# Re-ordering of weight splits, attention output scaling and the first expert gather on the Vector and Scalar queues

A Trainium2 kernel in raw Bass, reviewed for correctness before it was run.

## The reference

~~~python
import jax, jax.numpy as jnp
from jax import lax
import numpy as np
D_MODEL = 1024
BATCH = 1
SEQ = 256
DEPTH = 2
GRID_W = 64
N_FOURIER_GROUPS = 4
FOURIER_GROUP_DIM = D_MODEL // N_FOURIER_GROUPS
N_HEADS = 16
HEAD_DIM = D_MODEL // N_HEADS
WIN_H_MAX = 8
WIN_W = 16
D_FF_DENSE = 2816
N_EXPERTS = 8
TOP_K = 2
D_FF_EXPERT = 3584
MOE_BLOCK = 256
RMS_EPS = 1e-6
N_EVEN = (DEPTH + 1) // 2
N_ODD = DEPTH // 2
kernel_name = "hybrid_fnet_natten_moe_encoder"
def rms_norm(x, g):
    xf = x.astype(jnp.float32)
    y = xf * lax.rsqrt(jnp.mean(xf * xf, axis=-1, keepdims=True) + RMS_EPS)
    return (y * g.astype(jnp.float32)).astype(x.dtype)
def fourier_mixer(h, w_in, w_out):
    B, S, D = h.shape
    u = (h @ w_in).reshape(B, S, N_FOURIER_GROUPS, FOURIER_GROUP_DIM)
    f = jnp.fft.fft2(u.astype(jnp.float32), axes=(1, 3), norm="ortho").real
    return f.astype(h.dtype).reshape(B, S, D) @ w_out
def neighbourhood_attention(h, w_qkv, rpb, w_o):
    B, S, D = h.shape
    rows = S // GRID_W
    kh = min(WIN_H_MAX, rows)
    qkv = (h @ w_qkv).reshape(B, rows, GRID_W, 3, N_HEADS, HEAD_DIM)
    q = qkv[:, :, :, 0] * (HEAD_DIM ** -0.5)
    k = qkv[:, :, :, 1]
    v = qkv[:, :, :, 2]
    r = jnp.arange(rows)
    row_start = jnp.clip(r - kh // 2, 0, rows - kh)
    c = jnp.arange(GRID_W)
    col_start = jnp.clip(c - WIN_W // 2, 0, GRID_W - WIN_W)
    col_idx = col_start[:, None] + jnp.arange(WIN_W)[None, :]
    dr = row_start[:, None] + jnp.arange(kh)[None, :] - r[:, None] + (WIN_H_MAX - 1)
    dc = col_idx - c[:, None] + (WIN_W - 1)
    bias = rpb[:, dr[:, None, :, None], dc[None, :, None, :]]
    bias = jnp.moveaxis(bias, 1, 0).astype(jnp.float32)
    def row_block(args):
        q_r, s, b_r = args
        k_rows = lax.dynamic_slice_in_dim(k, s, kh, axis=1)
        v_rows = lax.dynamic_slice_in_dim(v, s, kh, axis=1)
        k_g = k_rows[:, :, col_idx]
        v_g = v_rows[:, :, col_idx]
        sc = jnp.einsum('bwhd,bawkhd->bhwak', q_r, k_g).astype(jnp.float32) + b_r[None]
        p = jax.nn.softmax(sc.reshape(B, N_HEADS, GRID_W, kh * WIN_W), axis=-1)
        p = p.reshape(sc.shape).astype(v.dtype)
        return jnp.einsum('bhwak,bawkhd->bwhd', p, v_g)
    out = lax.map(row_block, (jnp.moveaxis(q, 1, 0), row_start, bias))
    out = jnp.moveaxis(out, 0, 1).reshape(B, S, D)
    return out @ w_o
def swiglu(h, w_gate, w_up, w_down):
    return (jax.nn.silu(h @ w_gate) * (h @ w_up)) @ w_down
def moe_swiglu(h, w_router, b_router, w_gate, w_up, w_down):
    B, S, D = h.shape
    t = h.reshape(-1, D)
    T = t.shape[0]
    TK = T * TOP_K
    logits = (t @ w_router).astype(jnp.float32) + b_router.astype(jnp.float32)
    top_val, top_idx = lax.top_k(logits, TOP_K)
    gates = jax.nn.softmax(top_val, axis=-1)
    flat_e = top_idx.reshape(-1)
    flat_tok = jnp.arange(TK, dtype=jnp.int32) // TOP_K
    order = jnp.argsort(flat_e)
    e_sorted = flat_e[order]
    tok_sorted = flat_tok[order]
    g_sorted = gates.reshape(-1)[order]
    counts = jnp.bincount(flat_e, length=N_EXPERTS)
    padded = (counts + MOE_BLOCK - 1) // MOE_BLOCK * MOE_BLOCK
    start = jnp.cumsum(counts) - counts
    pend = jnp.cumsum(padded)
    pstart = pend - padded
    dest = pstart[e_sorted] + jnp.arange(TK) - start[e_sorted]
    n_blocks = -(-(TK + N_EXPERTS * (MOE_BLOCK - 1)) // MOE_BLOCK)
    row_tok = jnp.zeros((n_blocks * MOE_BLOCK,), jnp.int32).at[dest].set(tok_sorted)
    block_expert = jnp.minimum(
        jnp.searchsorted(pend, jnp.arange(n_blocks) * MOE_BLOCK, side='right'), N_EXPERTS - 1)
    xs = t[row_tok].reshape(n_blocks, MOE_BLOCK, D)
    def expert_block(args):
        xb, e = args
        return (jax.nn.silu(xb @ w_gate[e]) * (xb @ w_up[e])) @ w_down[e]
    ys = lax.map(expert_block, (xs, block_expert)).reshape(-1, D)
    y = ys[dest] * g_sorted[:, None].astype(h.dtype)
    out = jnp.zeros((T, D), h.dtype).at[tok_sorted].add(y)
    return out.reshape(B, S, D)
def setup_inputs(seed: int = 0) -> dict:
    key = jax.random.key(seed)
    ks = jax.random.split(key, 20)
    def w(k, shape, fan_in):
        return jax.random.normal(k, shape, jnp.float32) * (fan_in ** -0.5)
    return {
        "x": jax.random.normal(ks[0], (BATCH, SEQ, D_MODEL), jnp.float32),
        "norm_mix": 1.0 + 0.02 * jax.random.normal(ks[1], (DEPTH, D_MODEL), jnp.float32),
        "norm_ffn": 1.0 + 0.02 * jax.random.normal(ks[2], (DEPTH, D_MODEL), jnp.float32),
        "fourier_w_in": w(ks[3], (N_EVEN, D_MODEL, D_MODEL), D_MODEL),
        "fourier_w_out": w(ks[4], (N_EVEN, D_MODEL, D_MODEL), D_MODEL),
        "nat_w_qkv": w(ks[5], (N_ODD, D_MODEL, 3 * D_MODEL), D_MODEL),
        "nat_rpb": 0.1 * jax.random.normal(ks[6], (N_ODD, N_HEADS, 2 * WIN_H_MAX - 1, 2 * WIN_W - 1), jnp.float32),
        "nat_w_o": w(ks[7], (N_ODD, D_MODEL, D_MODEL), D_MODEL),
        "ffn_w_gate": w(ks[8], (N_EVEN, D_MODEL, D_FF_DENSE), D_MODEL),
        "ffn_w_up": w(ks[9], (N_EVEN, D_MODEL, D_FF_DENSE), D_MODEL),
        "ffn_w_down": w(ks[10], (N_EVEN, D_FF_DENSE, D_MODEL), D_FF_DENSE),
        "router_w": w(ks[11], (N_ODD, D_MODEL, N_EXPERTS), D_MODEL),
        "router_b": 0.01 * jax.random.normal(ks[12], (N_ODD, N_EXPERTS), jnp.float32),
        "expert_w_gate": w(ks[13], (N_ODD, N_EXPERTS, D_MODEL, D_FF_EXPERT), D_MODEL),
        "expert_w_up": w(ks[14], (N_ODD, N_EXPERTS, D_MODEL, D_FF_EXPERT), D_MODEL),
        "expert_w_down": w(ks[15], (N_ODD, N_EXPERTS, D_FF_EXPERT, D_MODEL), D_FF_EXPERT),
        "final_norm": 1.0 + 0.02 * jax.random.normal(ks[16], (D_MODEL,), jnp.float32),
    }
def reference(x, norm_mix, norm_ffn, fourier_w_in, fourier_w_out, nat_w_qkv, nat_rpb, nat_w_o,
              ffn_w_gate, ffn_w_up, ffn_w_down, router_w, router_b,
              expert_w_gate, expert_w_up, expert_w_down, final_norm):
    h = x
    for i in range(DEPTH):
        j = i // 2
        hn = rms_norm(h, norm_mix[i])
        if i % 2 == 0:
            mix = fourier_mixer(hn, fourier_w_in[j], fourier_w_out[j])
        else:
            mix = neighbourhood_attention(hn, nat_w_qkv[j], nat_rpb[j], nat_w_o[j])
        h = h + mix
        hn = rms_norm(h, norm_ffn[i])
        if i % 2 == 0:
            ff = swiglu(hn, ffn_w_gate[j], ffn_w_up[j], ffn_w_down[j])
        else:
            ff = moe_swiglu(hn, router_w[j], router_b[j], expert_w_gate[j], expert_w_up[j], expert_w_down[j])
        h = h + ff
    return rms_norm(h, final_norm)
_drawn_inputs = setup_inputs
def setup_inputs(seed=0):
    import zlib
    import numpy as np
    out = dict(_drawn_inputs(seed))
    spreads = {}
    factors = {'router_b': 4.34, 'final_norm': 2.865}
    for name, (base, spread) in spreads.items():
        noise = np.random.default_rng([zlib.crc32(name.encode()), seed]).standard_normal(out[name].shape)
        drawn = base * np.exp(spread * noise) if base else spread * noise
        out[name] = __import__('jax').numpy.asarray(drawn.astype(out[name].dtype))
    for name, factor in factors.items():
        out[name] = (out[name] * factor).astype(out[name].dtype)
    return out
~~~

## The kernel before

This version passed the check below.

Parts that the change does not touch are left out, as marked.

~~~python
import concourse.bass as bass
from concourse import mybir
from contextlib import ExitStack
import numpy as np
P = 128
D = 1024
S = 256
NB = S // P
KD = D // P
GRID = 64
ROWS = S // GRID
WIN_W = 16
WIN_H_MAX = 8
HEADS = 16
HD = D // HEADS
GROUP = 256
FF = 2816
FFE = 3584
NE = 8
EPS = 1e-6
BANK = 512
PIECE = 2048
RAW = 7
SPLIT = 3
KH = PIECE // BANK
KROW = PIECE // D
RPB_W = 2 * WIN_W - 1
SHIFTS = 2 * ROWS - 2
BIAS_STEPS = 4
SLIDE = 2 * GRID - 1
MASKED = -1e30
# ... lines 32 to 62 left out
STEPS = FFE // BANK
# ... lines 64 to 71 left out
PT = 4
EXPERT, AT = expert_pieces()
PER_EXPERT = len(EXPERT)
# ... lines 75 to 81 left out
def trunk(nc, x, norm_mix, norm_ffn, w_in, w_out, w_qkv, w_o, ffg, ffu, ffd, router_w, router_b,
          ewg, ewu, ewd, final_norm, gains_c, slide_c, dft_c, mask_c, ident_c, before_c, count_c, out):
    f32, f32r, bf16, i32 = mybir.dt.float32, mybir.dt.float32r, mybir.dt.bfloat16, mybir.dt.int32
    ALU, ACT, AX = mybir.AluOpType, mybir.ActivationFunctionType, mybir.AxisListType
# ... lines 86 to 89 left out
    def sb(name, shape, dt=f32):
        return nc.alloc_sbuf_tensor(name, shape, dt)
# ... lines 92 to 142 left out
    bank = {n: nc.alloc_psum_tensor(f"bank_{n}", [P, BANK], f32) for n in ("G0", "G1", "U0", "U1", "Y0", "Y1", "T0", "T1")}
    G, U, Y, T = ([bank[f"{n}0"], bank[f"{n}1"]] for n in "GUYT")
    TY = [T[0], T[1], Y[0], Y[1]]
    OTS = [G[0], G[1], U[0], Y[0]]
# ... lines 147 to 150 left out
    def sem(name):
        return nc.alloc_semaphore(name)
# ... lines 153 to 169 left out
    logitT_done, before_done, hnr_hi, hnr_lo, rw_hi_done, rw_lo_done, ones_done, logit_psum, gap_done, ratio_done, used_done, rank_psum, flag_done, dve_chain = (sem(n) for n in (
        "logitT_done", "before_done", "hnr_hi", "hnr_lo", "rw_hi_done", "rw_lo_done", "ones_done", "logit_psum", "gap_done", "ratio_done", "used_done", "rank_psum", "flag_done", "dve_chain"))
    e_xg_act, e_xg_dve, e_xT, e_silu, e_hid, e_hidT, e_hidT_hi, e_hidT_lo, e_selT, e_selT_copy, e_sel, e_gather, e_xhi, e_xlo, e_yhi, e_ylo, e_scatter, e_added = (
        sem("e_" + n) for n in ("xg_act", "xg_dve", "xT", "silu", "hid", "hidT", "hidT_hi", "hidT_lo", "selT", "selT_copy",
                                "sel", "gather", "xhi", "xlo", "yhi", "ylo", "scatter", "added"))
    e_y, moe_done, fin_gain, fin_act, fin_dve = (sem(n) for n in ("e_y", "moe_done", "fin_gain", "fin_act", "fin_dve"))
    W0 = at["wo"][0][0]
    DC = len(widths)
    EXPERTS = {0: (0, NE), 1: (NE, 2 * NE)}
# ... lines 179 to 184 left out
    STREAM = [TY, TY, TY, OTS]
    PARTS = PIECE // BANK
    FIRST_PART = 5
    OB = [U, Y]
    QK = layout([(f"qk{i}{b}", [P, BANK], f32) for i in range(2) for b in range(NB)], hidT_start)
    QK = [[QK[f"qk{i}{b}"] for b in range(NB)] for i in range(2)]
    OT = [U[0], Y[0], G[0], G[1]]
    WO = [[U[0], Y[0]], T]
# ... lines 193 to 202 left out
    def _(sp):
# ... lines 204 to 227 left out
        for b in range(NB):
            sp.wait_ge((fin_act, fin_dve)[b], 1)
            sp.dma_start(out[0, P * b:P * (b + 1), :], hn[:, b, :]).then_inc(s_out, 16)
        sp.wait_ge(s_out, 16 * NB)
    @block.gpsimd
    def _(pool):
# ... lines 234 to 239 left out
        for i in range(3):
            rstds(i)
        pool.wait_ge(a_pv, HEADS)
        for n, g in enumerate((norm_ffn[1:2, :], final_norm.rearrange("(a n) -> a n", a=1))):
            pool.dma_start(mo["gain"][:, n], g.partition_broadcast(P).rearrange("p a n -> p (a n)")).then_inc(s_gain, 16)
        pool.dma_start(mo["rw"][:], router_w[0].rearrange("(k p) n -> p k n", p=P)).then_inc(s_rout, 16)
        pool.dma_start(mo["rb"][:], router_b[0:1, :].partition_broadcast(P).rearrange("p a n -> p (a n)")).then_inc(s_rout, 16)
        pool.dma_start(mo["before"][:], before_c).then_inc(s_rout, 16)
        pool.dma_start(mo["count"][:], count_c).then_inc(s_rout, 16)
        nc.gpsimd.memset(mo["ones"][:], 1.0).then_inc(ones_done, 1)
        nc.gpsimd.memset(mo["slot"][:], -1.0).then_inc(ones_done, 1)
        pool.wait_ge(s_gain, 32)
        for c in range(2):
            pool.wait_ge(h_half, 4 + c + 1)
            cs = slice(BANK * c, BANK * (c + 1))
            nc.gpsimd.tensor_tensor(hn[:, :, cs], h[:, :, cs], mo["gain"][:, 0:1, cs].to_broadcast([P, NB, BANK]),
                                    ALU.mult).then_inc(hn_done, 1)
        rstds(3)
        rstds(4)
    @block.scalar
    def _(act):
        made = [0]
        def split_hi(j, E):
# ... lines 263 to 267 left out
            nc.scalar.activation(w_hi[w][:], raw[s][:], ACT.Copy).then_inc(hi_made, 1)
        def split_part(j, part):
            s, w, cs = slot_of(j, None, RAW), slot_of(j, None, SPLIT), slice(BANK * part, BANK * (part + 1))
            if part == 0:
                act.wait_ge(raw_in[s], 16 * (j // RAW + 1))
                act.wait_ge(piece_used, piece(j, None, SPLIT))
            last = nc.scalar.activation(w_hi[w][:, cs], raw[s][:, cs], ACT.Copy)
            if part < PARTS - 1:
                last.then_inc(part_made, 1)
            else:
                last.then_inc(hi_made, 1)
# ... lines 279 to 284 left out
        def squares(i):
# ... lines 286 to 288 left out
            for b in range(NB):
                terms = mo["hn_hi"] if i >= 3 else hn
                nc.scalar.activation(terms[:, b], h[:, b], ACT.Square, accum_out=sumsq[:, i, b:b + 1]).then_inc(sq_done, 1)
        def stream_hi(i, half):
# ... lines 293 to 333 left out
        def load_bias(step):
            half, rows = step // 2, HEADS * SHIFTS // 2
            r0 = rows * (step % 2)
            src = slide_c[half, r0:r0 + rows, 0:GRID]
            src = bass.AP(src.tensor, src.offset, [[1, GRID], [SLIDE, rows], [1, GRID]])
            act.dma_start(bias_raw[GRID * half:GRID * (half + 1), r0:r0 + rows], src).then_inc(s_bias[step], 16)
        def dense_hidden_hi(c, blocks=range(NB)):
# ... lines 341 to 376 left out
        for c in range(5):
            split_past(at["qkv"][c][-1])
            projected(act, qkv_psum, c, at["qkv"][c], 0)
            if 2 <= c < 4:
                act.wait_ge(qkT_psum, 2 * (c - 1))
            dst = QK[c % 2][0][:] if c < 4 else att["v"][:, 0, BANK * (c - 4):BANK * (c - 3)]
            nc.scalar.activation(dst, (G, U)[c % 2][0][:], ACT.Copy, scale=rstd[:, 2, 0:1]).then_inc(qkv_act, 1)
            if 1 <= c < 5:
                act.wait_ge(qkT_psum, 2 * c - 1)
                dst = att["qT"] if c < 3 else att["kT"]
                m = 4 * ((c - 1) % 2)
                nc.scalar.activation(dst[:, m:m + 2], two((T, Y)[(c - 1) % 2][0]), ACT.Copy).then_inc(qT_act, 1)
        split_past(W0 - 2)
        for i in range(HEADS + 2):
            if i == 4:
                projected(act, qkv_psum, 5, at["qkv"][5], 0)
                nc.scalar.activation(att["v"][:, 0, BANK:], U[1][:], ACT.Copy, scale=rstd[:, 2, 0:1]).then_inc(qkv_act, 1)
            if 0 <= i - FIRST_PART < 2 * PARTS:
                split_part(W0 + 1 + (i - FIRST_PART) // PARTS, (i - FIRST_PART) % PARTS)
            if i < HEADS:
                act.wait_ge(a_max, i + 1)
                if i >= 2:
                    act.wait_ge(a_pT, i - 1)
                for b in range(NB):
                    last = nc.scalar.activation(hid[i % 2][:, S * b:S * (b + 1)], silu_g[i % 2][:, S * b:S * (b + 1)],
                                                ACT.Exp, bias=att["neg_max"][:, i % 2, b:b + 1],
                                                accum_out=att["p_sum"][:, NB - 1 - b, i:i + 1])
                    last.then_inc(a_exp, 1)
            if 2 <= i < HEADS + 2:
                g = i - 2
                act.wait_ge(a_pT, g + 1)
                if g >= 2:
                    act.wait_ge(a_pv, g - 1)
                nc.scalar.activation(att["probT"][:, g % 2], T[g % 2][:], ACT.Copy).then_inc(a_pTcopy, 1)
            if i in (HEADS - 3, HEADS - 2):
                output_hi(i - (HEADS - 3))
        output_hi(2)
        output_hi(3)
        split_past(W0 + 1)
        act.wait_ge(s_rout, 64)
        nc.scalar.activation(mo["rw_hi"][:], mo["rw"][:], ACT.Copy).then_inc(rw_hi_done, 1)
        split_past(W0 + 2)
        stream_hi(3, 0)
        stream_hi(3, 1)
        squares(3)
        act.wait_ge(rstd_done, 4)
        act.wait_ge(hn_done, 2)
        for b in range(NB):
            nc.scalar.activation(mo["hn_hi"][:, b], hn[:, b], ACT.Copy, scale=rstd[:, 3, b:b + 1]).then_inc(hnr_hi, 1)
        split_past(W0 + 4)
        act.wait_ge(gap_done, 1)
        nc.scalar.activation(mo["ratio"][:], mo["gap"][:], ACT.Exp).then_inc(ratio_done, 1)
        def gather_copy(E1):
            act.wait_ge(e_gather, 2 * E1 - 1)
            nc.scalar.activation(mo["xg"][:, :BANK], G[1][:], ACT.Copy).then_inc(e_xg_act, 1)
# ... lines 432 to 445 left out
        def result_hi(E):
            for q in range(2):
# ... lines 448 to 451 left out
                nc.scalar.activation(mo["y_hi"][:, BANK * q:BANK * (q + 1)], Y[q][:], ACT.Copy).then_inc(e_yhi, 1)
        def expert(E, sweep):
            for j, (kind, c, half) in enumerate(EXPERT):
                if (kind, half) == ("gate", 1):
# ... lines 456 to 458 left out
                if (kind, c, half) == ("up", STEPS - 1, 1):
                    gather_copy(E + (sweep + 2))
                if (kind, c, half) == ("down", STEPS - 2, 0):
                    gather_hi(E + (sweep + 2))
                    hidden_hi(E, STEPS - 1)
                if (kind, c, half) == ("down", STEPS - 1, 1):
                    result_hi(E)
                split_hi(j + SPLIT, E)
        gather_copy(1)
        gather_hi(1)
        with act.Fori(*EXPERTS[0]) as E:
# ... lines 470 to 472 left out
        with act.If(over):
            gather_copy(NE + 2)
            gather_hi(NE + 2)
            with act.Fori(*EXPERTS[1]) as E:
# ... lines 477 to 479 left out
        act.wait_ge(fin_gain, 1)
        nc.scalar.activation(hn[:, 0], hn[:, 0], ACT.Copy, scale=rstd[:, 4, 0:1]).then_inc(fin_act, 1)
    @block.vector
    def _(dve):
        made = [0]
        chain = [0]
        def link(ins):
            chain[0] += 1
            ins.then_inc(dve_chain, 1)
            dve.wait_ge(dve_chain, chain[0])
        def split_lo(j, E):
            s, w = slot_of(j, E, RAW), slot_of(j, E, SPLIT)
            dve.wait_ge(hi_made, piece(j, E))
            nc.vector.tensor_tensor(w_lo[w][:], raw[s][:], w_hi[w][:].bitcast(f32), ALU.subtract).then_inc(lo_made, 1)
        def split_part(j, part):
            s, w, cs = slot_of(j, None, RAW), slot_of(j, None, SPLIT), slice(BANK * part, BANK * (part + 1))
            if part < PARTS - 1:
                dve.wait_ge(part_made, (PARTS - 1) * (j - (W0 + 1)) + part + 1)
            else:
                dve.wait_ge(hi_made, piece(j, None))
            last = nc.vector.tensor_tensor(w_lo[w][:, cs], raw[s][:, cs], w_hi[w][:, cs].bitcast(f32), ALU.subtract)
            if part == PARTS - 1:
                last.then_inc(lo_made, 1)
                made[0] += 1
        def split_past(n):
            while made[0] < min(n + SPLIT, N1):
                split_lo(made[0], None)
                made[0] += 1
        def rest(out_, whole, hi):
            return nc.vector.tensor_tensor(out_, whole, hi.bitcast(f32), ALU.subtract)
        def rest_scaled(out_, whole, scale, hi):
            return nc.vector.scalar_tensor_tensor(out=out_, in0=whole, scalar=scale, in1=hi.bitcast(f32),
                                                  op0=ALU.mult, op1=ALU.subtract)
# ... lines 513 to 519 left out
        def add_projection(pieces, psum, banks, c):
            for b in range(NB):
                projected(dve, psum, c, pieces[c], b)
                part = h[:, b, BANK * c:BANK * (c + 1)]
                last = nc.vector.tensor_tensor(part, banks[b][:], part, ALU.add)
            last.then_inc(h_half, 1)
        def mask_bias(step):
# ... lines 527 to 532 left out
            a = bias_raw[p0:p0 + GRID, r0:r0 + rows]
            back = bass.AP(a.tensor, a.offset + GRID - 1, [a.ap[0], [GRID, rows], [-1, GRID]])
            nc.vector.tensor_tensor(att["bias"][p0:p0 + GRID, r0:r0 + rows], back,
                                    mask[p0:p0 + GRID].unsqueeze(1).to_broadcast(full), ALU.add).then_inc(bias_done, 1)
        dve.wait_ge(s_const, 32)
# ... lines 538 to 570 left out
        def add_down(c, blocks=range(NB)):
            for b in blocks:
                projected(dve, d_down, c, at["down"][c], b)
                for q in range(2):
                    part = h[:, b, BANK * q:BANK * (q + 1)]
                    last = nc.vector.tensor_tensor(part, (Y, T)[b][q][:], part, ALU.add)
                last.then_inc(d_added, 1)
        dve.wait_ge(rstd_done, 2)
# ... lines 579 to 587 left out
                if c:
                    dve.wait_ge(d_hidT, NB * (c - 1) + b + 1)
                nc.vector.scalar_tensor_tensor(out=hid[b][:, :w], in0=U[b][:, :w], scalar=rstd[:, 1, b:b + 1],
                                               in1=silu_g[b][:, :w], op0=ALU.mult, op1=ALU.mult).then_inc(d_hid, 1)
            if 0 < c < DC - 1:
                split_past(at["down"][c - 1][-1])
                add_down(c - 1)
                if c <= BIAS_STEPS:
                    mask_bias(c - 1)
        n = at["down"][-1][-1]
        split_past(n - 2)
        add_down(DC - 2, [0])
        hidden_lo(DC - 1, [0])
        hidden_lo(DC - 1, [1])
        add_down(DC - 2, [1])
        split_past(n - 1)
        dve.wait_ge(d_added, NB * (DC - 1))
        for q in range(2):
            projected(dve, d_down, DC - 1, at["down"][-1], q)
            for b in range(NB):
                part = h[:, b, BANK * q:BANK * (q + 1)]
                last = nc.vector.tensor_tensor(part, (Y, U)[b][q][:], part, ALU.add)
            last.then_inc(h_half, 1)
            stream_lo(2, q)
        split_past(n + 1)
        dve.wait_ge(rstd_done, 3)
        for c in range(5):
            split_past(at["qkv"][c][-1])
            projected(dve, qkv_psum, c, at["qkv"][c], 1)
            if 2 <= c < 4:
                dve.wait_ge(qkT_psum, 2 * (c - 1))
            dst = QK[c % 2][1][:] if c < 4 else att["v"][:, 1, BANK * (c - 4):BANK * (c - 3)]
            nc.vector.tensor_scalar(dst, (G, U)[c % 2][1][:], rstd[:, 2, 1:2], None, ALU.mult).then_inc(qkv_dve, 1)
            if 1 <= c < 5:
                dve.wait_ge(qkT_psum, 2 * c)
                dst = att["qT"] if c < 3 else att["kT"]
                m = 4 * ((c - 1) % 2)
                nc.vector.tensor_copy(dst[:, m + 2:m + 4], two((T, Y)[(c - 1) % 2][1])).then_inc(qT_dve, 1)
        def head_bias(i):
            a = att["bias"][:, SHIFTS * i:SHIFTS * (i + 1)]
            return bass.AP(a.tensor, a.offset, [a.ap[0], [(ROWS - 2) * GRID, NB], [1, S]])
        dve.wait_ge(bias_done, BIAS_STEPS)
        def outputs(hg):
            hs = slice(HEADS // 2 * hg, HEADS // 2 * (hg + 1))
            dve.wait_ge(a_exp, NB * HEADS // 2 * (hg + 1))
            nc.vector.reciprocal(att["p_inv"][:, :, hs], att["p_sum"][:, :, hs]).then_inc(a_inv, 1)
            dve.wait_ge(a_inv, hg + 1)
            dve.wait_ge(a_pv, HEADS // 2 * (hg + 1))
            for b in range(NB):
                last = nc.vector.tensor_tensor(hn[:, b, BANK * hg:BANK * (hg + 1)].rearrange("p (h d) -> p h d", d=HD),
                                               OB[b][hg][:].rearrange("p (h d) -> p h d", d=HD),
                                               att["p_inv"][:, b, hs].unsqueeze(2).to_broadcast([P, HEADS // 2, HD]), ALU.mult)
            last.then_inc(a_out, 1)
        def output_lo(q):
            dve.wait_ge(a_ohi, q + 1)
            rest(act_lo[:, 2 * q:2 * q + 2], two(OT[q]), act_hi[:, 2 * q:2 * q + 2]).then_inc(a_olo, 1)
        split_past(W0 - 2)
        for i in range(HEADS):
            if i == 4:
                projected(dve, qkv_psum, 5, at["qkv"][5], 1)
                nc.vector.tensor_scalar(att["v"][:, 1, BANK:], Y[1][:], rstd[:, 2, 1:2], None, ALU.mult).then_inc(qkv_dve, 1)
            if 0 <= i - FIRST_PART - 1 < 2 * PARTS:
                split_part(W0 + 1 + (i - FIRST_PART - 1) // PARTS, (i - FIRST_PART - 1) % PARTS)
            if i == HEADS // 2 + 3:
                outputs(0)
            if i in (HEADS - 2, HEADS - 1):
                output_lo(i - (HEADS - 2))
            if i < HEADS:
                dve.wait_ge(a_score, i + 1)
                if i >= 2:
                    dve.wait_ge(a_exp, NB * (i - 1))
                nc.vector.scalar_tensor_tensor(out=silu_g[i % 2][:].rearrange("p (n k) -> p n k", n=NB), in0=two(G[i % 2]), scalar=float(HD) ** -0.5,
                                               in1=head_bias(i), op0=ALU.mult,
                                               op1=ALU.add).then_inc(a_biased, 1)
                dve.wait_ge(a_biased, i + 1)
                nc.vector.tensor_reduce(att["neg_max"][:, i % 2], silu_g[i % 2][:].rearrange("p (b k) -> p b k", b=NB),
                                        AX.X, ALU.max, negate=True).then_inc(a_max, 1)
        outputs(1)
        output_lo(2)
        output_lo(3)
        split_past(W0 + 1)
        dve.wait_ge(rw_hi_done, 1)
        rest(mo["rw_lo"][:], mo["rw"][:], mo["rw_hi"][:]).then_inc(rw_lo_done, 1)
        add_projection(at["wo"], ao_psum, WO[0], 0)
        split_past(W0 + 2)
        stream_lo(3, 0)
        add_projection(at["wo"], ao_psum, WO[1], 1)
        stream_lo(3, 1)
        dve.wait_ge(s_rout, 64)
        nc.vector.tensor_copy(mo["before_h"][:], mo["before"][:]).then_inc(before_done, 1)
        dve.wait_ge(logit_psum, 1)
        nc.vector.tensor_copy(mo["logitT"][:NE], G[0][:NE, :S]).then_inc(logitT_done, 1)
        def token_rest(b):
            dve.wait_ge(hnr_hi, b + 1)
            rest_scaled(mo["hn_lo"][:, b], hn[:, b], rstd[:, 3, b:b + 1], mo["hn_hi"][:, b]).then_inc(hnr_lo, 1)
        dve.wait_ge(rstd_done, 4)
        dve.wait_ge(logit_psum, 2)
        full = [P, NB, NE]
        def each_token(t):
            return t.unsqueeze(2).to_broadcast(full)
        iota = mo["count"][:, 0:NE].unsqueeze(1).to_broadcast(full)
        for b in range(NB):
            link(nc.vector.scalar_tensor_tensor(out=mo["logit"][:, b], in0=G[1][:, NE * b:NE * (b + 1)], scalar=rstd[:, 3, b:b + 1],
                                                in1=mo["rb"][:], op0=ALU.mult, op1=ALU.add))
        for n, (src, one) in enumerate((("logit", "first"), ("rest", "second"))):
            link(nc.vector.tensor_reduce(mo["top"][:, n], mo[src][:], AX.X, ALU.max))
            link(nc.vector.tensor_tensor(mo["eq"][:], mo[src][:], each_token(mo["top"][:, n]), ALU.is_equal))
            link(nc.vector.scalar_tensor_tensor(out=mo["cand"][:], in0=iota, scalar=-float(NE), in1=mo["eq"][:],
                                                op0=ALU.add, op1=ALU.mult))
            link(nc.vector.tensor_reduce(mo["idx"][:, n], mo["cand"][:], AX.X, ALU.min))
            link(nc.vector.tensor_scalar(mo["idx"][:, n], mo["idx"][:, n], float(NE), None, ALU.add))
            link(nc.vector.tensor_tensor(mo[one][:], iota, each_token(mo["idx"][:, n]), ALU.is_equal))
            if n == 0:
                link(nc.vector.scalar_tensor_tensor(out=mo["rest"][:], in0=mo["first"][:], scalar=-3e38,
                                                    in1=mo["logit"][:], op0=ALU.mult, op1=ALU.add))
        nc.vector.tensor_tensor(mo["used"][:], mo["first"][:], mo["second"][:], ALU.add).then_inc(used_done, 1)
        nc.vector.tensor_tensor(mo["gap"][:], mo["top"][:, 1], mo["top"][:, 0], ALU.subtract).then_inc(gap_done, 1)
        dve.wait_ge(used_done, 1)
        dve.wait_ge(rank_psum, 1)
        dve.wait_ge(ones_done, 2)
        slots = mo["slot"][:, :, 0:NE]
        link(nc.vector.scalar_tensor_tensor(out=slots, in0=T[1][:, 0:NB * NE].rearrange("p (b e) -> p b e", b=NB),
                                            scalar=1.0, in1=mo["used"][:], op0=ALU.add, op1=ALU.mult))
        link(nc.vector.tensor_scalar(slots, slots, -1.0, None, ALU.add))
        def select(sweep, e):
            for b in range(NB):
                last = nc.vector.tensor_scalar(mo["sel"][:, b], mo["count"][:, P * sweep:P * (sweep + 1)],
                                               mo["slot"][:, b, bass.ds(e, 1)], None, ALU.is_equal)
            last.then_inc(e_sel, 1)
        def gather_copy(E1):
            dve.wait_ge(e_gather, 2 * E1)
            nc.vector.tensor_copy(mo["xg"][:, BANK:], U[1][:]).then_inc(e_xg_dve, 1)
        def gather_lo(E1):
            for q in range(2):
                dve.wait_ge(e_xhi, 2 * E1 - 1 + q)
                rest(mo["xg_lo"][:, 4 * q:4 * q + 4], four((G, U)[q][1]), mo["xg_hi"][:, 4 * q:4 * q + 4]).then_inc(e_xlo, 1)
        def hidden(E, c):
            dve.wait_ge(e_silu, E * STEPS + (c + 1))
            dve.wait_ge(piece_used, piece(AT["up", c, 1], E))
            if c != 1:
                dve.wait_ge(e_hidT, E * STEPS + max(c - 1, 0))
            nc.vector.tensor_tensor(hid[c % 2][:], U[c % 2][:], silu_g[c % 2][:], ALU.mult).then_inc(e_hid, 1)
        def hidden_rest(E, c):
            dve.wait_ge(e_hidT_hi, E * STEPS + (c + 1))
            rest(hidT_lo[c % 2][:], T[c % 2][:], hidT_hi[c % 2][:]).then_inc(e_hidT_lo, 1)
        def next_selection(E, e, sweep):
            dve.wait_ge(e_selT, E + 1)
            dve.wait_ge(e_scatter, 2 * E)
            nc.vector.tensor_copy(mo["selT"][:], T[1][:, :NB * P].rearrange("p (b t) -> p b t", b=NB)).then_inc(e_selT_copy, 1)
            select(sweep, e + 1)
        def result_rest(E):
            for q in range(2):
# ... lines 740 to 742 left out
        def add_result(E, e):
            for q in range(2):
                dve.wait_ge(e_scatter, 2 * E + 1 + q)
                for b in range(NB):
                    part = h[:, b, BANK * q:BANK * (q + 1)]
                    src = T[q] if b == 0 else (G, U)[q][1]
                    last = nc.vector.scalar_tensor_tensor(out=part, in0=src[:], scalar=mo["weight"][:, b, bass.ds(e, 1)],
                                                          in1=part, op0=ALU.mult, op1=ALU.add)
            last.then_inc(e_added, 1)
        def expert(E, sweep):
            e = E - NE if sweep else E
            for j, (kind, c, half) in enumerate(EXPERT):
                if (kind, c, half) == ("gate", 0, 1):
                    next_selection(E, e, sweep)
                elif (kind, half) == ("gate", 1):
                    hidden_rest(E, c - 1)
                if (kind, half) == ("up", 1):
                    hidden(E, c)
                    if c == STEPS - 1:
                        gather_copy(E + (sweep + 2))
                if (kind, c, half) == ("down", STEPS - 2, 0):
                    gather_lo(E + (sweep + 2))
                    hidden_rest(E, STEPS - 1)
                if (kind, c, half) == ("down", STEPS - 1, 1):
                    result_rest(E)
                    add_result(E, e)
                split_lo(j + SPLIT, E)
        select(0, 0)
        token_rest(0)
        token_rest(1)
        link(nc.vector.tensor_reduce(mo["most"][:], T[1][:, NB * NE:(NB + 1) * NE], AX.X, ALU.max))
        nc.vector.tensor_scalar(mo["flag"][:], mo["most"][:], float(P), None, ALU.is_gt).then_inc(flag_done, 1)
        dve.wait_ge(ratio_done, 1)
        link(nc.vector.tensor_scalar(mo["den"][:], mo["ratio"][:], 1.0, None, ALU.add))
        link(nc.vector.reciprocal(mo["g1"][:], mo["den"][:]))
        link(nc.vector.tensor_tensor(mo["g2"][:], mo["ratio"][:], mo["g1"][:], ALU.mult))
        link(nc.vector.tensor_tensor(mo["first"][:], mo["first"][:], each_token(mo["g1"][:]), ALU.mult))
        link(nc.vector.tensor_tensor(mo["second"][:], mo["second"][:], each_token(mo["g2"][:]), ALU.mult))
        link(nc.vector.tensor_tensor(mo["weight"][:], mo["first"][:], mo["second"][:], ALU.add))
        split_past(W0 + 4)
        gather_copy(1)
        gather_lo(1)
        with dve.Fori(*EXPERTS[0]) as E:
            expert(E, 0)
        dve.wait_ge(flag_done, 1)
        over = dve.value_load(mo["flag"][0:1, 0:1], min_val=0, max_val=1)
        with dve.If(over):
            dve.wait_ge(e_gather, 2 * (NE + 1))
            select(1, 0)
            gather_copy(NE + 2)
            gather_lo(NE + 2)
            with dve.Fori(*EXPERTS[1]) as E:
                expert(E, 1)
            dve.wait_ge(e_added, 2 * NE)
        dve.wait_ge(e_added, NE)
        dve.sem_inc(moe_done, 1)
        dve.wait_ge(s_gain, 32)
        for b in range(NB):
            nc.vector.tensor_tensor(hn[:, b], h[:, b], mo["gain"][:, 1], ALU.mult).then_inc(fin_gain, 1)
        dve.wait_ge(rstd_done, 5)
        dve.wait_ge(fin_gain, NB)
        nc.vector.tensor_scalar(hn[:, 1], hn[:, 1], rstd[:, 4, 1:2], None, ALU.mult).then_inc(fin_dve, 1)
    @block.tensor
    def _(pe):
# ... lines 807 to 872 left out
        def channel_dft(m):
            g0 = m // 2 * 2
            pe.wait_ge(pt_lo_done, g0 + 2)
            if m >= 2:
                pe.wait_ge(ft_lo_done, m - 1)
            terms = [(k, part) for k in range(2) for part in range(2)]
            for n, (k, part) in enumerate(terms):
                o = (0, 2 * S)[part] + P * (m % 2)
                last = three(Y[m % 2][:, :S], fo["dft_hi"][:, k, o:o + P], fo["dft_lo"][:, k, o:o + P],
                             fo["pt_hi"][:, (g0 + k) % PT, S * part:S * (part + 1)],
                             fo["pt_lo"][:, (g0 + k) % PT, S * part:S * (part + 1)], n == 0, n == len(terms) - 1)
            last.then_inc(ft_psum, 1)
        for g in range(KD // 2 + 1):
# ... lines 886 to 970 left out
        def quarter(j, half, b, bk):
            ready(j, None)
            wh, wl = parts(j, None, KH)
            for k in range(KH):
                kk = KH * half + k
                last = three(bk[:], act_hi[:, kk, P * b:P * (b + 1)], act_lo[:, kk, P * b:P * (b + 1)],
                             wh[:, k], wl[:, k], kk == 0, kk == KD - 1)
            return last
        def v_product(half, b):
            last = quarter(at["qkv"][5][half], half, b, OB[b][1])
            if b == NB - 1:
                last.then_inc(piece_used, 1)
            elif half:
                last.then_inc(qkv_psum, 1)
        def outputs_transposed(half):
            pe.wait_ge(a_out, half + 1)
            for q in (2 * half, 2 * half + 1):
                for k in range(2):
                    for b in range(NB):
                        o, kk = S * k + P * b, 2 * q + k
                        last = nc.tensor.transpose(OT[q][:, o:o + P], hn[:, b, P * kk:P * (kk + 1)], ident[:])
                last.then_inc(a_oT, 1)
        def wo_product(c, half, b):
            pe.wait_ge(a_olo, 2 * half + 2)
            last = quarter(at["wo"][c][half], half, b, WO[c][b])
            if b == NB - 1:
                last.then_inc(piece_used, 1)
            elif half:
                last.then_inc(ao_psum, 1)
        pe.wait_ge(qkv_act, 4)
        pe.wait_ge(qT_dve, 2)
# ... lines 1002 to 1006 left out
        for i in range(HEADS + 3):
            if i < HEADS:
                m, p0 = i // 2, HD * (i % 2)
                if i >= 2:
                    pe.wait_ge(a_biased, i - 1)
                for b in range(NB):
                    n = NB - 1 - b
                    last = nc.tensor.matmul(G[i % 2][:, S * n:S * (n + 1)], att["qT"][p0:p0 + HD, m, P * b:P * (b + 1)],
                                            att["kT"][p0:p0 + HD, m, :], start=True, stop=True)
                last.then_inc(a_score, 1)
            if 2 <= i < HEADS + 2:
                g = i - 2
                pe.wait_ge(a_exp, NB * (g + 1))
                if g >= 2:
                    pe.wait_ge(a_pTcopy, g - 1)
# ... lines 1022 to 1026 left out
            if i >= 3:
                g = i - 3
                pe.wait_ge(a_pTcopy, g + 1)
                if g == HEADS // 2:
                    pe.wait_ge(qkv_act, 6)
                    pe.wait_ge(qkv_dve, 6)
                o = HD * (g % (HEADS // 2))
                for b in range(NB):
                    for k in range(NB):
                        last = nc.tensor.matmul(OB[b][g // (HEADS // 2)][:, o:o + HD], att["probT"][:, g % 2, S * k + P * b:S * k + P * (b + 1)],
                                                att["v"][:, k, HD * g:HD * (g + 1)], start=(k == 0), stop=(k == NB - 1))
                last.then_inc(a_pv, 1)
            if i < 3:
                v_product((i + 1) // 2, (i + 1) % 2)
# ... lines 1041 to 1071 left out
        def gather(E1=None):
            terms = [(part, b) for part in ("hn_hi", "hn_lo") for b in range(NB)]
            for n, (part, b) in enumerate(terms):
                if E1 == 1 and part == "hn_lo":
                    pe.wait_ge(hnr_lo, b + 1)
                for q in range(2):
                    last = nc.tensor.matmul((G, U)[q][1][:], mo["sel"][:, b], mo[part][:, b, BANK * q:BANK * (q + 1)],
                                            start=(n == 0), stop=(n == len(terms) - 1))
                    if n == len(terms) - 1:
                        last.then_inc(e_gather, 1)
        def transpose_tokens(E1):
            for q in range(2):
# ... lines 1084 to 1087 left out
                last.then_inc(e_xT, 1)
        def expert(E, sweep):
            def columns(kind, c, bk):
                for half in range(2):
                    j = AT[kind, c, half]
                    ready(j, E)
                    if (kind, c) == ("gate", 0):
                        pe.wait_ge(e_xlo, 2 * (E + sweep) + half + 1)
                    wh, wl = parts(j, E, KH)
                    for k in range(KH):
# ... lines 1098 to 1128 left out
            for c in range(STEPS):
# ... lines 1130 to 1136 left out
                if c == 0:
                    pe.wait_ge(e_added, E)
                    pe.wait_ge(e_sel, E + (sweep + 1))
                    for b in range(NB):
                        last = nc.tensor.transpose(T[1][:, P * b:P * (b + 1)], mo["sel"][:, b].bitcast(f32), ident[:])
                    last.then_inc(e_selT, 1)
                else:
# ... lines 1144 to 1147 left out
                if 1 <= c < STEPS - 1:
                    down(c - 1, 0)
                    down(c - 1, 1)
            pe.wait_ge(e_sel, E + (sweep + 2))
            pe.wait_ge(e_hid, E * STEPS + (STEPS - 1))
            gather()
            down(STEPS - 2, 0)
            transpose_tokens(E + (sweep + 2))
            hidden_transposes(STEPS - 1)
            down(STEPS - 2, 1)
            down(STEPS - 1, 0)
            down(STEPS - 1, 1)
            pe.wait_ge(e_selT_copy, E + 1)
            pe.wait_ge(e_xlo, 2 * (E + (sweep + 2)))
            for q in range(2):
                pe.wait_ge(e_ylo, 2 * E + 1 + q)
# ... lines 1164 to 1169 left out
        pe.wait_ge(hnr_hi, NB)
        pe.wait_ge(e_sel, 1)
        gather(1)
        transpose_tokens(1)
# ... lines 1174 to 1177 left out
        with pe.If(over):
            pe.wait_ge(e_added, NE)
            pe.wait_ge(e_sel, NE + 2)
            gather()
            transpose_tokens(NE + 2)
# ... lines 1183 to 1185 left out
_INS = ["x", "norm_mix", "norm_ffn", "fourier_w_in", "fourier_w_out", "nat_w_qkv", "nat_w_o",
        "ffn_w_gate", "ffn_w_up", "ffn_w_down", "router_w", "router_b", "expert_w_gate", "expert_w_up",
        "expert_w_down", "final_norm"]
_OUTS = [((1, S, D), "float32")]
def shape_constants():
# ... lines 1191 to 1197 left out
    count = np.tile(np.arange(S, dtype=np.float32), (P, 1))
    return {"dft": dft, "mask": mask, "ident": np.eye(P, dtype=np.float32), "before": before, "count": count}
def kernel(**inputs):
    import concourse.bacc as bacc
# ... lines 1202 to 1210 left out
    for name, a in [(n, inputs[n]) for n in _INS] + [("gains", gains), ("slide", slide)] + list(shape_constants().items()):
        a = np.ascontiguousarray(a)
        arrays[f"in_{name}"] = a
        args.append(nc.dram_tensor(f"in_{name}", a.shape, mybir.dt.from_np(a.dtype), kind="ExternalInput").ap())
    for i, (shape, dtype) in enumerate(_OUTS):
        args.append(nc.dram_tensor(f"out_{i}", shape, mybir.dt.from_np(np.dtype(dtype)), kind="ExternalOutput").ap())
# ... lines 1217 to 1220 left out
~~~

## The change

The change moves work off the critical path of the attention and mixture-of-experts phases. Only one output-projection piece is now split in parts inside the attention loop, and the next is split whole after it. The scaling of attention outputs is spread over two head iterations, with one `a_out` increment per token block. Vector copies the first expert's gathered tokens and forms their low halves before the overflow flag and gate weights, so that TensorE can enter the expert loop sooner.

~~~diff
--- before.py
+++ after.py
@@ -390,10 +390,10 @@
         for i in range(HEADS + 2):
             if i == 4:
                 projected(act, qkv_psum, 5, at["qkv"][5], 0)
                 nc.scalar.activation(att["v"][:, 0, BANK:], U[1][:], ACT.Copy, scale=rstd[:, 2, 0:1]).then_inc(qkv_act, 1)
-            if 0 <= i - FIRST_PART < 2 * PARTS:
-                split_part(W0 + 1 + (i - FIRST_PART) // PARTS, (i - FIRST_PART) % PARTS)
+            if 0 <= i - FIRST_PART < PARTS:
+                split_part(W0 + 1, i - FIRST_PART)
             if i < HEADS:
                 act.wait_ge(a_max, i + 1)
                 if i >= 2:
                     act.wait_ge(a_pT, i - 1)
@@ -409,8 +409,9 @@
                     act.wait_ge(a_pv, g - 1)
                 nc.scalar.activation(att["probT"][:, g % 2], T[g % 2][:], ACT.Copy).then_inc(a_pTcopy, 1)
             if i in (HEADS - 3, HEADS - 2):
                 output_hi(i - (HEADS - 3))
+        split_past(W0)
         output_hi(2)
         output_hi(3)
         split_past(W0 + 1)
         act.wait_ge(s_rout, 64)
@@ -493,9 +494,9 @@
             nc.vector.tensor_tensor(w_lo[w][:], raw[s][:], w_hi[w][:].bitcast(f32), ALU.subtract).then_inc(lo_made, 1)
         def split_part(j, part):
             s, w, cs = slot_of(j, None, RAW), slot_of(j, None, SPLIT), slice(BANK * part, BANK * (part + 1))
             if part < PARTS - 1:
-                dve.wait_ge(part_made, (PARTS - 1) * (j - (W0 + 1)) + part + 1)
+                dve.wait_ge(part_made, part + 1)
             else:
                 dve.wait_ge(hi_made, piece(j, None))
             last = nc.vector.tensor_tensor(w_lo[w][:, cs], raw[s][:, cs], w_hi[w][:, cs].bitcast(f32), ALU.subtract)
             if part == PARTS - 1:
@@ -599,16 +600,16 @@
         add_down(DC - 2, [0])
         hidden_lo(DC - 1, [0])
         hidden_lo(DC - 1, [1])
         add_down(DC - 2, [1])
-        split_past(n - 1)
         dve.wait_ge(d_added, NB * (DC - 1))
         for q in range(2):
             projected(dve, d_down, DC - 1, at["down"][-1], q)
             for b in range(NB):
                 part = h[:, b, BANK * q:BANK * (q + 1)]
                 last = nc.vector.tensor_tensor(part, (Y, U)[b][q][:], part, ALU.add)
             last.then_inc(h_half, 1)
+            split_past(n - 1 + q)
             stream_lo(2, q)
         split_past(n + 1)
         dve.wait_ge(rstd_done, 3)
         for c in range(5):
@@ -626,16 +627,16 @@
         def head_bias(i):
             a = att["bias"][:, SHIFTS * i:SHIFTS * (i + 1)]
             return bass.AP(a.tensor, a.offset, [a.ap[0], [(ROWS - 2) * GRID, NB], [1, S]])
         dve.wait_ge(bias_done, BIAS_STEPS)
-        def outputs(hg):
+        def output(hg, b):
             hs = slice(HEADS // 2 * hg, HEADS // 2 * (hg + 1))
-            dve.wait_ge(a_exp, NB * HEADS // 2 * (hg + 1))
-            nc.vector.reciprocal(att["p_inv"][:, :, hs], att["p_sum"][:, :, hs]).then_inc(a_inv, 1)
-            dve.wait_ge(a_inv, hg + 1)
-            dve.wait_ge(a_pv, HEADS // 2 * (hg + 1))
-            for b in range(NB):
-                last = nc.vector.tensor_tensor(hn[:, b, BANK * hg:BANK * (hg + 1)].rearrange("p (h d) -> p h d", d=HD),
+            if b == 0:
+                dve.wait_ge(a_exp, NB * HEADS // 2 * (hg + 1))
+                nc.vector.reciprocal(att["p_inv"][:, :, hs], att["p_sum"][:, :, hs]).then_inc(a_inv, 1)
+                dve.wait_ge(a_inv, hg + 1)
+                dve.wait_ge(a_pv, HEADS // 2 * (hg + 1))
+            last = nc.vector.tensor_tensor(hn[:, b, BANK * hg:BANK * (hg + 1)].rearrange("p (h d) -> p h d", d=HD),
                                                OB[b][hg][:].rearrange("p (h d) -> p h d", d=HD),
                                                att["p_inv"][:, b, hs].unsqueeze(2).to_broadcast([P, HEADS // 2, HD]), ALU.mult)
             last.then_inc(a_out, 1)
         def output_lo(q):
@@ -645,12 +646,12 @@
         for i in range(HEADS):
             if i == 4:
                 projected(dve, qkv_psum, 5, at["qkv"][5], 1)
                 nc.vector.tensor_scalar(att["v"][:, 1, BANK:], Y[1][:], rstd[:, 2, 1:2], None, ALU.mult).then_inc(qkv_dve, 1)
-            if 0 <= i - FIRST_PART - 1 < 2 * PARTS:
-                split_part(W0 + 1 + (i - FIRST_PART - 1) // PARTS, (i - FIRST_PART - 1) % PARTS)
-            if i == HEADS // 2 + 3:
-                outputs(0)
+            if 0 <= i - FIRST_PART - 1 < PARTS:
+                split_part(W0 + 1, i - FIRST_PART - 1)
+            if i - (HEADS // 2 + 3) in range(NB):
+                output(0, i - (HEADS // 2 + 3))
             if i in (HEADS - 2, HEADS - 1):
                 output_lo(i - (HEADS - 2))
             if i < HEADS:
                 dve.wait_ge(a_score, i + 1)
@@ -661,9 +662,11 @@
                                                op1=ALU.add).then_inc(a_biased, 1)
                 dve.wait_ge(a_biased, i + 1)
                 nc.vector.tensor_reduce(att["neg_max"][:, i % 2], silu_g[i % 2][:].rearrange("p (b k) -> p b k", b=NB),
                                         AX.X, ALU.max, negate=True).then_inc(a_max, 1)
-        outputs(1)
+        split_past(W0)
+        for b in range(NB):
+            output(1, b)
         output_lo(2)
         output_lo(3)
         split_past(W0 + 1)
         dve.wait_ge(rw_hi_done, 1)
@@ -708,20 +711,20 @@
         slots = mo["slot"][:, :, 0:NE]
         link(nc.vector.scalar_tensor_tensor(out=slots, in0=T[1][:, 0:NB * NE].rearrange("p (b e) -> p b e", b=NB),
                                             scalar=1.0, in1=mo["used"][:], op0=ALU.add, op1=ALU.mult))
         link(nc.vector.tensor_scalar(slots, slots, -1.0, None, ALU.add))
-        def select(sweep, e):
-            for b in range(NB):
-                last = nc.vector.tensor_scalar(mo["sel"][:, b], mo["count"][:, P * sweep:P * (sweep + 1)],
-                                               mo["slot"][:, b, bass.ds(e, 1)], None, ALU.is_equal)
-            last.then_inc(e_sel, 1)
         def gather_copy(E1):
             dve.wait_ge(e_gather, 2 * E1)
             nc.vector.tensor_copy(mo["xg"][:, BANK:], U[1][:]).then_inc(e_xg_dve, 1)
         def gather_lo(E1):
             for q in range(2):
                 dve.wait_ge(e_xhi, 2 * E1 - 1 + q)
                 rest(mo["xg_lo"][:, 4 * q:4 * q + 4], four((G, U)[q][1]), mo["xg_hi"][:, 4 * q:4 * q + 4]).then_inc(e_xlo, 1)
+        def select(sweep, e):
+            for b in range(NB):
+                last = nc.vector.tensor_scalar(mo["sel"][:, b], mo["count"][:, P * sweep:P * (sweep + 1)],
+                                               mo["slot"][:, b, bass.ds(e, 1)], None, ALU.is_equal)
+            last.then_inc(e_sel, 1)
         def hidden(E, c):
             dve.wait_ge(e_silu, E * STEPS + (c + 1))
             dve.wait_ge(piece_used, piece(AT["up", c, 1], E))
             if c != 1:
@@ -769,8 +772,12 @@
                 split_lo(j + SPLIT, E)
         select(0, 0)
         token_rest(0)
         token_rest(1)
+        split_past(W0 + 3)
+        gather_copy(1)
+        gather_lo(1)
+        split_past(W0 + 4)
         link(nc.vector.tensor_reduce(mo["most"][:], T[1][:, NB * NE:(NB + 1) * NE], AX.X, ALU.max))
         nc.vector.tensor_scalar(mo["flag"][:], mo["most"][:], float(P), None, ALU.is_gt).then_inc(flag_done, 1)
         dve.wait_ge(ratio_done, 1)
         link(nc.vector.tensor_scalar(mo["den"][:], mo["ratio"][:], 1.0, None, ALU.add))
@@ -778,11 +785,8 @@
         link(nc.vector.tensor_tensor(mo["g2"][:], mo["ratio"][:], mo["g1"][:], ALU.mult))
         link(nc.vector.tensor_tensor(mo["first"][:], mo["first"][:], each_token(mo["g1"][:]), ALU.mult))
         link(nc.vector.tensor_tensor(mo["second"][:], mo["second"][:], each_token(mo["g2"][:]), ALU.mult))
         link(nc.vector.tensor_tensor(mo["weight"][:], mo["first"][:], mo["second"][:], ALU.add))
-        split_past(W0 + 4)
-        gather_copy(1)
-        gather_lo(1)
         with dve.Fori(*EXPERTS[0]) as E:
             expert(E, 0)
         dve.wait_ge(flag_done, 1)
         over = dve.value_load(mo["flag"][0:1, 0:1], min_val=0, max_val=1)
@@ -982,9 +986,9 @@
                 last.then_inc(piece_used, 1)
             elif half:
                 last.then_inc(qkv_psum, 1)
         def outputs_transposed(half):
-            pe.wait_ge(a_out, half + 1)
+            pe.wait_ge(a_out, NB * (half + 1))
             for q in (2 * half, 2 * half + 1):
                 for k in range(2):
                     for b in range(NB):
                         o, kk = S * k + P * b, 2 * q + k
~~~

## The check

The check is the build for the chip, then a run in the instruction-level simulator with its race detector on. The run must end, and the outputs must be finite and agree with the reference within bounds. The ways it can end:

A. it passes
B. a data race: two accesses to the same memory (SBUF, PSUM or DRAM) that nothing orders, a PSUM bank conflict among them
C. a semaphore race: a wait that different increments can meet, or an increment or clear that is not ordered with a wait and can change what the wait sees
D. deadlock or hang: instructions wait on each other for ever, whether the build finds the cycle, the simulator stops, or the run times out
E. NaN or inf turns up in an output or on the way
F. wrong values: finite, but they differ from the reference by more than the check allows
G. a read of memory that was never written or still holds another tile's data, or an access out of bounds
H. the build refuses the kernel: no space, an operand or instruction that the hardware rules do not allow, or a check of the builder such as low-precision accumulation
I. the chip stops the program with an error

## The review, before the run

**T[1] at the start of the expert loop (least trusted).**
- `T[1]` holds the router ranks in columns 0:16 and the per-expert counts in columns 16:24.
- Vector reads the counts late: `link(nc.vector.tensor_reduce(mo["most"][:], T[1][:, NB * NE:(NB + 1) * NE], ...))`.
- In step `c == 0` of the first expert, TensorE writes `T[1][:, P * b:P * (b + 1)]` for b = 0, 1. That is columns 0:256, which cover 16:24.
- Before the change, `gather_lo(1)` came after this read on the Vector queue. TensorE's `pe.wait_ge(e_xlo, 2 * (E + sweep) + half + 1)` in gate column 0 therefore ordered the read before the overwrite.
- Now both `e_xlo` increments, and the low halves of W0+4, W0+5 and W0+6, come before the read.
- With E = 0, the visible waits ahead of the transposes are `e_added >= 0`, which is trivial, and `e_sel >= 1`, met by `select(0, 0)`. Neither covers the `most` read.
- `flag_done` and `dve_chain` are not visibly waited on by TensorE before this loop.

**Where the transposes sit.** The omitted lines matter here.
- If up column 0 came first, its second half needs piece W0+7. That piece's low half is made inside Vector's loop, after `most`, and would restore the order.
- The visible schedule suggests otherwise. Vector calls `next_selection` at `("gate", 0, 1)` and `hidden_rest(E, c - 1)` at later `("gate", c, 1)`. Each call sits next to the piece TensorE has just used.
- The tail follows the same pattern: `hidden_transposes(STEPS - 1)` follows `down(STEPS - 2, 0)`, and both other engines answer at that piece.
- The transposes therefore most likely lie between gate 0 and up 0, needing only W0+4 and W0+5. Nothing then orders the PSUM read and write.
- In practice gate 0 probably lasts long enough for the read to finish, so values may be right. A happens-before detector would still report the pair.

**`a_out`.** There are now two increments per half, four in total. The waits are `NB * (half + 1)` = 2 and 4, all increments come from Vector in order, and the counts match.

**`output(0, 1)` at i = 12.**
- It reads `Y[0]` and `p_inv`. The `a_pv >= 8` and `a_inv >= 1` waits at i = 11 on the same queue cover both.
- TensorE reuses `U[0]` and `Y[0]` only after `a_out >= 2`.
- Reaching i = 12 needs `a_score >= 12`. A hang needs the omitted `outputs_transposed(0)` call to precede TensorE's score 11. ScalarE consumes its result at i = 13, so a call at about 12 is likely and safe.

**Parts and W0+2.**
- `part_made` gets three increments, met by waits 1, 2, 3.
- `split_past(W0)` makes exactly W0+2 on both engines. Its hi half needs `piece_used >= W0`, reached at TensorE's i = 2.
- Vector makes its low half before `output(1, b)` and ScalarE its hi half before `output_hi(2)`, so `outputs_transposed(1)` closes no cycle.

**Dense-to-QKV boundary.**
- `split_past(n - 1 + q)` makes n+1 and then n+2. The old order already required hi(n+1) before `h_half`.
- hi(n+2) needs only piece n-1 used. Nothing visible on ScalarE waits for `stream_lo(2, 1)` first.
- The `w_lo` slots stay protected through `hi_made`, which follows `piece_used`.

**Early gather.**
- `token_rest` still precedes it, so `hnr_lo` is available to `gather(1)`.
- `gap_done` is raised earlier, so ScalarE reaches `gather_copy(1)` and `gather_hi(1)` without needing the later gate chain.
- The router logits in `G[1]` are read before `e_sel`, so `gather(1)` overwrites them safely.

**Shapes, numerics, build.** Operands and arithmetic are the same as before. Moving `def select` changes nothing. No new allocation or unwritten read appears.

Chances: A 0.29, B 0.60, C 0.01, D 0.06, E 0.01, F 0.02, G 0.005, H 0.005, I 0.00.

Forecast: B.

## The result

The version failed with a data race.

~~~text
PsumBankConflict: PSUM bank conflict (core 0): PE WRITE(bank_T1) and the earlier DVE READ(bank_T1) both use PSUM bank 7, partitions 0-31, and nothing orders them: the earlier instruction is DVE instruction #258 and engine PE is only synchronized with DVE instructions through #256. Two engines may not access one 2048-byte PSUM bank within the same 32-partition quadrant at the same time, reads included and whether or not their bytes overlap (here partitions 0-127 on DVE and 0-127 on PE): the bank is one single-ported RAM per partition and the hardware does not arbitrate. On trn2 the NEFF runs to completion and NRT reports TRAINIUM_NC_ERROR_TYPE_PSUM_COLLISION (NRT_EXEC_COMPLETED_WITH_ERR, code 1004), a colliding read can return corrupted data and a colliding Activation or DVE write is mostly dropped; measured for every pairing of a PE write, an Activation read or write and a DVE read or write in one block, clean across quadrants and across banks. Order the two with a semaphore wait, or put them on different banks. (neuron-cc's scheduler fences such pairs, in a pass concourse does not run; Tile serializes the accesses to each PSUM bank.)
Prior Instruction I-2658 : DVE TensorReduce out=[dt.float32@most_90_set:[[1, 128], [1, 1]]] in=[dt.float32@bank_T1_set+16:[[512, 128], [1, 8]]] op=AluOpType.max axis=AxisListType.X  update:S[dve_chain]++1
Current Instruction I-5526 :  PE Matmult wait:S[e_sel]>=R[PE_tmp_5523] out=[dt.float32@bank_T1_set:[[512, 128], [1, 128]]] in=[dt.float32@ident_set:[[128, 128], [1, 128]], dt.float32@sel_63_set:[[256, 128], [1, 128]]] start_tensor_calc=True stop_tensor_calc=True is_transpose=True tile_size=(128, 128) tile_position=(0, 0) 
~~~

## The repair

A later version passed the same check. Against the failing version:

~~~diff
--- before.py
+++ after.py
@@ -767,24 +767,24 @@
                     gather_lo(E + (sweep + 2))
                     hidden_rest(E, STEPS - 1)
                 if (kind, c, half) == ("down", STEPS - 1, 1):
                     result_rest(E)
                     add_result(E, e)
                 split_lo(j + SPLIT, E)
         select(0, 0)
         token_rest(0)
         token_rest(1)
+        link(nc.vector.tensor_reduce(mo["most"][:], T[1][:, NB * NE:(NB + 1) * NE], AX.X, ALU.max))
+        nc.vector.tensor_scalar(mo["flag"][:], mo["most"][:], float(P), None, ALU.is_gt).then_inc(flag_done, 1)
         split_past(W0 + 3)
         gather_copy(1)
         gather_lo(1)
         split_past(W0 + 4)
-        link(nc.vector.tensor_reduce(mo["most"][:], T[1][:, NB * NE:(NB + 1) * NE], AX.X, ALU.max))
-        nc.vector.tensor_scalar(mo["flag"][:], mo["most"][:], float(P), None, ALU.is_gt).then_inc(flag_done, 1)
         dve.wait_ge(ratio_done, 1)
         link(nc.vector.tensor_scalar(mo["den"][:], mo["ratio"][:], 1.0, None, ALU.add))
         link(nc.vector.reciprocal(mo["g1"][:], mo["den"][:]))
         link(nc.vector.tensor_tensor(mo["g2"][:], mo["ratio"][:], mo["g1"][:], ALU.mult))
         link(nc.vector.tensor_tensor(mo["first"][:], mo["first"][:], each_token(mo["g1"][:]), ALU.mult))
         link(nc.vector.tensor_tensor(mo["second"][:], mo["second"][:], each_token(mo["g2"][:]), ALU.mult))
         link(nc.vector.tensor_tensor(mo["weight"][:], mo["first"][:], mo["second"][:], ALU.add))
         with dve.Fori(*EXPERTS[0]) as E:
             expert(E, 0)
~~~

## Which parts matter

Each of these was run through the same check:

- only the part of the repair at lines 776 to 776 (from `split_past(W0 + 3)`) of the failing version: failed with a data race, as before
- only the part of the repair at lines 780 to 781 (from `link(nc.vector.tensor_reduce(mo["most"][:], T[1][:, NB * NE:(NB + 1) *`) of the failing version: deadlocked ("DeadlockException: Deadlock detected! / simulate(): machine quiescent with 7 timeline(s) still parked — deadlock: /   core 0 I-1789: parked on SemWait { wait: SyncWait { sync_type: semaphore, id: 185, ant_name: Some("flag_done"), wait_mode: sem_ge_imm, wait_value: Some(1), wait_reg: None }, receive_overhead_ns: 4 }")

## Why

**The fault.** `T[1]` is one PSUM bank with two uses around the start of the first expert loop. Vector reads columns 16:24, the per-expert counts, in `link(nc.vector.tensor_reduce(mo["most"][:], T[1][:, NB * NE:(NB + 1) * NE], AX.X, ALU.max))`. TensorE later writes the transposes of the selection into `T[1][:, P * b:P * (b + 1)]` at `c == 0`. The first of these covers columns 0:128, so the bytes overlap as well as the bank.

**What ordered them before.** No TensorE wait shown ahead of the transposes names this read.
- `pe.wait_ge(e_added, E)` is trivial at E = 0.
- `pe.wait_ge(e_sel, E + (sweep + 1))` is met by `select(0, 0)`, which precedes the read in both versions.
- The cover came from program order. The read stood before `gather_lo(1)` on the Vector queue, and TensorE waits in gate column 0 with `pe.wait_ge(e_xlo, 2 * (E + sweep) + half + 1)`. At E = 0 and sweep 0 that asks for 1 and then 2, which are the two increments of `gather_lo(1)`.

**What the change did.** It moved `gather_copy(1)`, `gather_lo(1)` and `split_past(W0 + 4)` in front of the read. Both `e_xlo` increments now happen before the read, so the same wait no longer covers it.

**Matching the message.** The read is Vector instruction #258, and TensorE is synchronized through #256. After `split_past(W0 + 3)` has made piece W0+5, `split_past(W0 + 4)` makes exactly one more, W0+6. If the tool numbers Vector's compute instructions consecutively, #256 is the second subtraction of `gather_lo(1)`, #257 is that split and #258 is the read. The numbering rule is not shown, but the order in the code agrees.

The trip is E = 0. From E = 1 on, `e_added >= E` needs an increment that Vector makes inside its loop, after the read. The message also shows that TensorE reaches the transposes without first waiting for anything Vector makes after #256.

**The repair.** It moves the read and the `flag` comparison back in front of `split_past(W0 + 3)`, ahead of `gather_lo(1)`. `link` also makes Vector wait for the read to complete through `dve_chain` before it goes on. TensorE's `e_xlo` waits therefore again imply that the read is finished. This is a real ordering, so it cures the race rather than silencing the check. The early gather is kept.

**The two parts are one move.**
- Inserting the two lines before `split_past(W0 + 3)` alone leaves the old late read in place, and the run failed with the race as before.
- Deleting the two late lines alone removes the only visible increment of `flag_done`. In code order that increment stood before `with dve.Fori(*EXPERTS[0]) as E:`, and Vector's `dve.wait_ge(flag_done, 1)` stands after that loop. Nothing shown can then satisfy the wait. The parked instruction I-1789 waits on `flag_done >= 1`; which engine it belongs to is not shown.

For this race, what the repair restores is the place of the read, and of the wait for its completion, ahead of the `e_xlo` increments of `gather_lo(1)`. Keeping the `flag` comparison next to the read is natural, but whether it could stay late was not run.

**Unrelated lines.** The repair leaves the split-part changes, the `a_out` counts, the `output(hg, b)` rewrite, the dense boundary and the moved `def select` as they were, and the later version passed.

**Not settled.** The message does not say whether the two accesses overlapped in simulated time, or whether the outputs of the failing version were wrong.

## On a chip

It could do harm on a chip: the Trainium skill's PSUM page says that a TensorE write and a VectorE read of one bank and quadrant at once raise an error with status 1004 and give the reader mostly wrong data, and the tool message gives the same status and says that a colliding read can return corrupted data. By the code, a read that came after the transposes would take 0/1 selection values for counts and could clear `flag`, so that an overflow sweep is skipped; this was not run. Whether the accesses would really meet depends on the timing of the queues, including how long TensorE's gate column takes, which nothing shown measures.

## The review in hindsight

The review was right in letter and cause. The deciding step was asking which wait had covered the `most` read in the old order: "TensorE's `pe.wait_ge(e_xlo, 2 * (E + sweep) + half + 1)` in gate column 0 therefore ordered the read before the overwrite", followed by the finding that both increments now come before the read.

It then tested the two remaining waits with E = 0 and found neither sufficient. The lines that place the transposes were left out, so it inferred their position from Vector's `next_selection` call at `("gate", 0, 1)`. The message supports that inference: TensorE had not waited for anything past #256. The review also separated "values may be right" from what a detector of ordering reports, which fits a message that lists the read as the earlier access. No real flaw shows.

## What to carry to other kernels

When work on one queue is moved ahead of an older read, list every semaphore increment that the moved work carries, and ask which other engine was using that increment as proof that the older read had finished. A reused PSUM bank may be guarded only by such a by-product of program order, with no wait that names the read. Check the first loop trip with real numbers, because a wait such as `e_added >= E` is empty at E = 0. The bank and quadrant are what must be ordered, as the Trainium skill's PSUM page states, whether or not the columns overlap.
